# A change to a kernel

A Trainium2 kernel in raw Bass. Each change is traced through the code before it is run; then its result is given, and at the end why.

## The inputs

From the reference program:

~~~python
D_MODEL = 2048
BATCH = 1
SEQ = 256
DEPTH = 1
D_MIX = D_MODEL
HEAD_DIM = 128
ATT_HEADS = (D_MIX // 2) // HEAD_DIM
D_ATT = ATT_HEADS * HEAD_DIM
D_RNN = D_MIX - D_ATT
RNN_BLOCKS = 8
RNN_BLOCK = D_RNN // RNN_BLOCKS
CONV_WIDTH = 4
LRU_C = 8.0
Q_BLOCK = 128
COL_Q = 0
COL_K = COL_Q + D_ATT
COL_V = COL_K + D_ATT
COL_F = COL_V + D_ATT
COL_RX = COL_F + ATT_HEADS
COL_RG = COL_RX + D_RNN
D_IN_PROJ = COL_RG + D_RNN
N_GROUPS = 4
EXPERTS_PER_GROUP = 8
N_EXPERTS = N_GROUPS * EXPERTS_PER_GROUP
TOP_K_INNER = 2
D_EXPERT = D_MODEL // 8
D_PLE = 256
FORGET_BIAS_INIT = 2.0
EPS = 1e-6
N_HEADS_DIFF = 6
N_HEADS_MOBA = 4
N_HEADS_DIL = 6
N_SELF_HEADS = N_HEADS_DIFF + N_HEADS_MOBA + N_HEADS_DIL
W_DIFF = N_HEADS_DIFF * HEAD_DIM
W_MOBA = N_HEADS_MOBA * HEAD_DIM
W_DIL = N_HEADS_DIL * HEAD_DIM
MIX_WIDTH = W_DIFF + W_MOBA + W_DIL
DIFF_QK_DIM = HEAD_DIM // 2
MOBA_BLOCK = 256
MOBA_TOPK = 3
MOBA_Q_CHUNK = 64
DIL_PAIRS = ((128, 1), (512, 4), (2048, 16))
N_MEM = 256
def setup_inputs(seed=0):
    out = dict(first_inputs(seed))
    for name, value in second_inputs(seed + 1).items():
        if name != "x":
            out[name + "_2"] = value
    return out
def setup_inputs(seed=0):
    import zlib
    import numpy as np
    out = dict(_drawn_inputs(seed))
    spreads = {}
    factors = {'mix_norm': 3.053,
     'q_norm': 5.334,
     'k_norm': 5.74,
     'b_rec_gate': 8.0,
     'b_in_gate': 8.0,
     'ple_norm': 8.0,
     'g_mix_2': 3.879,
     'diff_lambda_2': 5.557,
     'diff_subln_2': 6.719,
     'g_cross_2': 8.0,
     'g_mem_2': 8.0,
     'g_ffn_2': 4.649,
     'conv_b_2': 31.081,
     'g_final_2': 7.756}
    for name, (base, spread) in spreads.items():
        noise = np.random.default_rng([zlib.crc32(name.encode()), seed]).standard_normal(out[name].shape)
        drawn = base * np.exp(spread * noise) if base else spread * noise
        out[name] = __import__('jax').numpy.asarray(drawn.astype(out[name].dtype))
    for name, factor in factors.items():
        out[name] = (out[name] * factor).astype(out[name].dtype)
    return out
~~~

## The kernel

This version passes the check below. Parts that the changes do not touch are left out, as marked.

~~~python
import math
from contextlib import ExitStack
import numpy as np
import concourse.bass as bass
from concourse import mybir
F32 = mybir.dt.float32
F32R = mybir.dt.float32r
BF16 = mybir.dt.bfloat16
I32 = mybir.dt.int32
ALU = mybir.AluOpType
ACT = mybir.ActivationFunctionType
AX_X = mybir.AxisListType.X
P = 128
S = 256
TT = S // P
D = 2048
KT = D // P
HEADS1 = 8
RNN_T = 8
N_GROUPS, PER_GROUP = 4, 8
N_EXPERTS = N_GROUPS * PER_GROUP
D_EXPERT = 256
D_PLE = 256
N_DIFF, N_MOBA, N_DIL = 6, 4, 6
# ... lines 25 to 34 left out
SLOTS = 64
PAIRS = N_EXPERTS // 2
# ... lines 37 to 54 left out
END2 = tuple(sum(8 if b[0] == VAL else 4 for b in BLOCKS2[:i + 1]) for i in range(len(BLOCKS2)))
FIRST2 = 7
# ... lines 57 to 62 stand in the diff
NORM2 = 8
V_GAIN = 0
# ... lines 65 to 70 left out
DIFF_SCALE = 64 ** -0.5
HEAD_SCALE = 128 ** -0.5
class Count:
    def __init__(self):
        self.n, self.i, self.per, self.end = 0, None, 0, 0
    def enter(self, i, per, start=0):
        self.i, self.per, self.first, self.start = i, per, self.n, start
# ... lines 78 to 80 left out
    def at(self, k=0, div=1, mul=1):
        v = (self.n + k) // div * mul
        if self.i is None:
            return v
        assert self.per % div == 0
        turn = self.per // div * mul
        return self.i * turn + (v - self.start * turn)
def program(nc, I, out):
    ctx = ExitStack()
    with ctx:
        def sb(name, shape, dt=F32):
            return ctx.enter_context(nc.sbuf_tensor(name, shape, dt))
        def sem(name):
            return ctx.enter_context(nc.semaphore(name))
        h = sb("h", [P, TT, D])
        vec = sb("vec", [P, N_VEC])
        ident = sb("ident", [P, P])
        mean = sb("mean", [P, P])
# ... lines 99 to 104 stand in the diff
        sp8 = sb("sp8", [P, RNN_T])
        lru_t = sb("lru_t", [P, 6, RNN_T])
        qg = sb("qg", [P, 2])
        pick = sb("pick", [P, 16])
        stat = sb("stat", [P, 2, 4])
# ... lines 110 to 112 left out
        def at(name, kb, shape, dt=F32):
            off = int(kb * 1024)
            assert off + (2 if dt == BF16 else 4) * int(np.prod(shape[1:])) <= size, (name, off, shape, size)
            return nc.alloc_sbuf_tensor_at(name, shape, dt, offset=base + off)
# ... lines 117 to 121 left out
        xh, xl = xhl[:, 0, :, :], xhl[:, 1, :, :]
        xg = at("xg", 64, [P, 2, KT, 2 * P])
        xT = at("xT", 64, [P, KT, S])
        ring_size = 96 * 1024
        base, size = base + ring_size, size - ring_size
        hs = at("hs", 0, [P, TT, D])
# ... lines 128 to 171 left out
        key = at("key", 20, [P, TT, N_EXPERTS])
        desc = at("desc", 20.5, [P, TT, N_EXPERTS])
        desc4 = at("desc4", 21, [P, TT, N_GROUPS])
        g_sh = at("g_sh", 21.25, [P, TT, N_GROUPS])
        g_e = at("g_e", 21.5, [P, TT, N_GROUPS])
# ... lines 177 to 188 stand in the diff
        tri = at("tri", 23, [P, P])
        iota = at("iota", 90.75, [P, SLOTS])
        G = at("G", 23, [P, TT, N_EXPERTS * SLOTS], BF16)
        GT = at("GT", 31, [P, 2, S], F32R)
        taken = at("taken", 22.625, [P, TT, N_EXPERTS], BF16)
        pos = at("pos", 91, [P, TT, N_EXPERTS])
# ... lines 195 to 204 left out
        sg = at("sg", 69, [P, 2, 256])
        hid = at("hid", 71, [P, 2, 256])
        hid_t = at("hid_t", 16, [P, 2, P])
        ov_w = at("ov_w", 49, [P, KT, 256])
        phl = at("phl", 33, [P, 2, KT, S], F32R)
# ... lines 210 to 217 stand in the diff
        bias = at("bias", 48, [P, N_SELF, S])
        mem = at("mem", 64, [P, TT, D])
# ... lines 220 to 246 left out
        tp = [ctx.enter_context(nc.psum_tensor(f"tp{b}", [P, 512], F32)) for b in range(2)]
        ps = [ctx.enter_context(nc.psum_tensor(f"ps{b}", [P, 512], F32)) for b in range(2)]
# ... lines 249 to 254 left out
        chunk_used = sem("chunk_used")
        acc_free = [sem(f"acc_free{b}") for b in range(2)]
        act_step, dve_step = sem("act_step"), sem("dve_step")
        x_in = [sem(f"x_in{i}") for i in range(4)]
        vec_in, ident_in = sem("vec_in"), sem("ident_in")
# ... lines 260 to 266 stand in the diff
        f_split, f_done, f_z, f_y, f_abs, c_ready = (sem(n) for n in
                                                     ("f_split", "f_done", "f_z", "f_y", "f_abs", "c_ready"))
# ... lines 269 to 275 left out
        pt_mm, pt_copy, o_mm, o_hi, o_lo = sem("pt_mm"), sem("pt_copy"), sem("o_mm"), sem("o_hi"), sem("o_lo")
        o_sq = sem("o_sq")
# ... lines 278 to 288 stand in the diff
        w_ready, y_hi, y_ready = sem("w_ready"), sem("y_hi"), sem("y_ready")
        ov_list, ov_in, ov_pe, ov_act, ov_dve = (sem(n) for n in ("ov_list", "ov_in", "ov_pe", "ov_act", "ov_dve"))
        p_in, pT_ready, gate_ready = sem("p_in"), sem("pT_ready"), sem("gate_ready")
        half_done = sem("half_done")
# ... lines 293 to 304 left out
        def _(sp):
            n = Count()
            def load(pieces):
                r = n.n % RING
                if n.n >= RING:
                    sp.wait_ge(chunk_used, n.at(1 - RING))
# ... lines 311 to 328 left out
            for c in range(RING):
                if c < 4:
                    for t in range(TT):
                        sp.dma_start(h[:, t, c * 512:(c + 1) * 512],
                                     I["x"][0, t * P:(t + 1) * P, c * 512:(c + 1) * 512]).then_inc(x_in[c], 16)
# ... lines 334 to 446 left out
        def _(pool):
            pool.dma_start(ident[:, :], I["ident"]).then_inc(ident_in, 16)
            pool.dma_start(vec[:, :], I["vec"]).then_inc(vec_in, 16)
            pool.wait_ge(n_tp, 3)
            pool.dma_start(lamv[:, :, :], I["diff_lambda_2"].broadcast_to((P, 4, 64))).then_inc(lam_in, 16)
            pool.dma_start(tab[:, :], I["rel_bias_table_2"]).then_inc(small_in, 16)
            pool.dma_start(onehot[:, :], I["onehot"]).then_inc(small_in, 16)
            pool.dma_start(addend[:, :], I["addend"]).then_inc(small_in, 16)
            pool.dma_start(iscale[:, :], I["iscale"]).then_inc(small_in, 16)
            pool.wait_ge(b_f, 1)
            pool.dma_start(frev_d, frev[:, :]).then_inc(b_out, 16)
            pool.dma_start(w_rec[:, :, :], I["w_rec_gate"][0].rearrange("n i j -> i n j")).then_inc(gates_in, 16)
            pool.dma_start(w_ing[:, :, :], I["w_in_gate"][0].rearrange("n i j -> i n j")).then_inc(gates_in, 16)
            pool.wait_ge(consts, 1)
            pool.dma_start(f_raw[:, 0:KT * 8], I["w_f"]).then_inc(late_in, 16)
            pool.dma_start(negsel[:, :, :], I["negsel"]).then_inc(late_in, 16)
            pool.dma_start(causal[:, :], I["causal"]).then_inc(late_in, 16)
            pool.wait_ge(gate_mm, RNN_T)
            pool.memset(rt_raw[:, KT * N_ROUTER:], 0.0).then_inc(rt_pad, 1)
            pool.dma_start(rt_raw[:, 0:KT * N_ROUTER], I["w_router"]).then_inc(rt_in, 16)
            pool.wait_ge(b_out, 16)
            pool.dma_start(skew_d, frev_d.rearrange("u (a m) -> u a m", a=1).broadcast_to((N_SELF, P, 384))).then_inc(b_rows, 16)
            pool.wait_ge(o_lo, HEADS1)
            pool.wait_ge(rnn_lo, 2)
            pool.dma_start(pT[:, :, :], I["pT"]).then_inc(p_in, 16)
            pool.dma_start(desc[:, :, :], I["desc"]).then_inc(moe_in, 16)
# ... lines 473 to 489 stand in the diff
            pool.wait_ge(a_lo, FF_T // 2)
            pool.wait_ge(a_hi, FF_T // 2)
            pool.dma_start(gfin[:, :], I["g_final_2"].rearrange("(a n) -> a n", a=1).broadcast_to((P, D))).then_inc(gf_in, 16)
# ... lines 493 to 525 left out
        def pair_cols(g):
            return slice(g * P, g * P + P)
# ... lines 528 to 536 stand in the diff
            norms = Count()
            spreads = Count()
            def three(o, wh, wl, ah_, al_, first, last, weights_stationary):
# ... lines 540 to 565 left out
            def feature_chunk(o, ahl, c):
# ... lines 567 to 570 left out
                mm.then_inc(chunk_used, 1)
# ... lines 572 to 578 left out
            def wide_features(ahl, before, first=0):
# ... lines 580 to 592 left out
                for c, w in ahead:
                    half(w, c, 1).then_inc(chunk_used, 1)
# ... lines 595 to 617 left out
            def tokens(operand, chunks=KT // 2, before=None):
                o = take()
                for c in range(chunks):
                    if before:
                        before(c)
                    token_chunk(o, operand, c, chunks)
            def current(k):
                return xh[:, k, :], xl[:, k, :]
            def norm_step(src, k, g):
                if 8 * k + g >= 2:
                    pe.wait_ge(n_lo, 8 * k + g - 1)
                for j in range(2):
                    f = slice((2 * g + j) * P, (2 * g + j + 1) * P)
                    for t in range(TT):
                        mm = pe.transpose(tp[g % 2][:, j * S + t * P:j * S + t * P + P], src[:, t, f], ident[:, :])
                mm.then_inc(n_tp, 1)
# ... lines 634 to 643 left out
            def leading(src, there=lambda g: None, rows=True, idle=0, there_after=None, made=0, begin=0):
                k = norms.n
                norms.n += 1
                def before(c):
                    now = made + 2 * (c - begin)
                    for g in range(now, now + 2) if made <= now < 8 else ():
                        there(g)
                        norm_step(src, k, g)
                    if c == 0:
                        run_in(idle)
                        if there_after:
                            there_after()
                    pe.wait_ge(n_lo, 8 * k + c + 1)
                    if c == 7 and rows:
                        spread_rows()
                return before
            def beside(src, there):
                k = norms.n
                norms.n += 1
                def before(c):
# ... lines 664 to 666 left out
            def added_before(ago=4):
                at_block = bl.n
                def there(g):
                    if g % 2 == 0:
                        q = at_block - ago + g // 2
                        pe.wait_ge(acc_free[q % 2], q // 2 + 1)
                return there
            def scored(a, s, operands, scores_extra=None):
                A = AT[a]
# ... lines 676 to 689 left out
            def turned(a, u):
                A = AT[a]
# ... lines 692 to 699 left out
            def valued(a, u, v):
                A = AT[a]
# ... lines 702 to 714 left out
            def attend(a, operands, values, scores_extra=None, fill=lambda s, half: None, ready=lambda s, half: None):
                N = AT[a]["units"]
# ... lines 717 to 796 left out
            def mix1(k):
                if k < HEADS1:
                    return o1[:, 0, k, :], o1[:, 1, k, :]
                return rnn_h[:, k - HEADS1, :], rnn_l[:, k - HEADS1, :]
            def mix1_ready(c):
                if c < HEADS1 // 2:
# ... lines 803 to 812 stand in the diff
                    before(k // 2)
                w = slice(k * N_ROUTER, k * N_ROUTER + P)
                mm = three(ps[0][:, 0:S], rt_hi[:, w], rt_lo[:, w], xh[:, k, :], xl[:, k, :], k == 0, k == KT - 1, True)
            mm.then_inc(rt_mm, 1)
            pe.wait_ge(rt_copy, 1)
# ... lines 818 to 826 stand in the diff
            pe.matmul(ps[0][:, 32:64], tri_b[:, :], taken[:, 1, :], start=False, stop=True, skip_group_check=True)
# ... lines 828 to 841 stand in the diff
                o = use()
# ... lines 843 to 849 left out
            def scatter(g, k):
# ... lines 851 to 855 left out
                pe.matmul(o[:, :], GT[:, g % 2, q], yl[:, cs], start=False, stop=True, skip_group_check=True).then_inc(t_done, 1)
            def transpose(g):
                pe.wait_ge(hid_ready, g + 1)
# ... lines 859 to 866 left out
            def weights():
                o = use()
                for g in range(PAIRS):
                    for m in range(3 * TT):
                        mm = pe.matmul(o[:, 2 * g:2 * g + 2], G[:, m % TT, pair_cols(g)], c3[:, m // TT, m % TT, 2 * g:2 * g + 2],
                                       start=m == 0, stop=m == 3 * TT - 1, skip_group_check=True)
                mm.then_inc(t_done, 1)
            def gate_up(g, c):
# ... lines 875 to 890 stand in the diff
            def down(g, j):
                step = STEPS * g + 4 + j
                s0 = GROUP[step % STEP]
                if j == 0:
                    pe.wait_ge(hid_lo, g + 1)
# ... lines 896 to 901 left out
                for c in range(2):
                    for b in range(2):
                        for e in range(2):
                            r = slice(64 * e, 64 * e + 64)
                            n5 = slice(b * 512, b * 512 + 512)
                            mm = pe.matmul(acc[c][r, n5], hid_t[:, j, r], mw[:, s0 + 2 * e + c, n5], start=j == 0, stop=j == 1,
                                           skip_group_check=True)
                mm.then_inc(w_used, 1)
# ... lines 910 to 915 stand in the diff
                if g < PAIRS - 2:
# ... lines 917 to 919 left out
            for g in range(PAIRS):
# ... lines 921 to 936 left out
            with pe.If(count > 0):
                pe.wait_ge(y_ready, 2 * PAIRS)
                after_steps(pe)
                for k in range(KT // 2):
                    if k >= 2:
                        pe.wait_ge(ov_act, k - 1)
# ... lines 943 to 949 left out
                pe.wait_ge(ov_act, KT // 2)
# ... lines 951 to 973 left out
            def last_scatter(k):
                pe.wait_ge(y_ready, 2 * (PAIRS - 1) + (1 if k < 4 else 2))
# ... lines 976 to 1080 left out
            made = Count()
# ... lines 1082 to 1109 left out
        def _(act):
# ... lines 1111 to 1114 left out
            norms, rows = Count(), Count()
# ... lines 1116 to 1123 left out
            def consume(k):
                for _ in range(k):
                    split(AHEAD)
                    n.n += 1
            def own(ins):
                ins.then_inc(act_step, 1)
                steps.n += 1
# ... lines 1131 to 1140 left out
            def norm_part(hi, g):
                k = norms.n
                act.wait_ge(n_tp, 8 * k + g + 1)
                for j in range(2):
                    kt = 2 * g + j
                    o = act.activation(hi[:, kt, :], tp[g % 2][:, j * S:(j + 1) * S], ACT.Copy,
                                       scale=col(V_GAIN + k * KT + kt))
                o.then_inc(n_hi, 1)
# ... lines 1149 to 1161 left out
            def exps(a, s):
                A = AT[a]
                sneg, e, _ = A["t"]
# ... lines 1165 to 1175 left out
            def copied(a, u):
                A = AT[a]
# ... lines 1178 to 1183 left out
            def attend(a, outputs, beside):
                N = AT[a]["units"]
# ... lines 1186 to 1261 left out
            act.activation(z_y[:, :], z_n[:, :], ACT.Exp, scale=-1.0).then_inc(f_y, 1)
            act.wait_ge(ms_mm, 1)
            act.activation(inv[:, :], ps[0][0:8, :], ACT.Sqrt, bias=eps[0:8, 0:1]).then_inc(ms_root, 1)
            consume(1)
            act.wait_ge(inv_ready, 1)
            act.activation(inv_h[:, :], inv[:, :], ACT.Copy).then_inc(inv_hi, 1)
            consume(11)
            bl.n += 2
            def out1(u):
                act.wait_ge(o_mm, u + 1)
                act.activation(o1[:, 0, u, :], bank(AT[0], "outs", u)[:, 0:S], ACT.Copy).then_inc(o_hi, 1)
# ... lines 1273 to 1283 left out
            act.activation(rnn_h[:, 0:6, :], gel[:, 0:6, :], ACT.Copy).then_inc(rnn_hi, 1)
            gelu(slice(6, 8), 1)
            act.wait_ge(rnn_ready, 2)
            act.activation(rnn_h[:, 6:8, :], gel[:, 6:8, :], ACT.Copy).then_inc(rnn_hi, 1)
            consume(8)
            act.wait_ge(rt_in, 16)
            act.wait_ge(rt_pad, 1)
            act.activation(rt_hi[:, :], rt_raw[:, :], ACT.Copy).then_inc(rt_e, 1)
# ... lines 1292 to 1311 stand in the diff
                               ACT.Copy).then_inc(acc_free[bl.n % 2], 1)
                bl.n += 1
# ... lines 1314 to 1322 left out
            tu = Count()
            def quad_slots(q):
# ... lines 1325 to 1333 stand in the diff
                act.wait_ge(w_used, STEPS * (g + 1))
                for b in range(2):
# ... lines 1336 to 1351 stand in the diff
                if g < PAIRS - 2:
                    gathered(g // 2 + 1, g % 2 * 4 + q)
                tu.n += 1 if g else 0
            for g in range(PAIRS):
                if g:
                    evict(g - 1)
                moved(g, 0)
                moved(g, 1)
# ... lines 1360 to 1366 stand in the diff
                transposed(g)
                moved(g, 3)
                if g % 2 and g // 2 + 2 < PAIRS // 2:
                    quad_slots(g // 2 + 2)
            n.end = N_CHUNKS
            count = act.value_load(over_i[0:1, 0:1], min_val=0, max_val=MAX_OVER)
            act.wait_ge(w_used, STEPS * PAIRS - STEP + 2)
            split(0)
            split(1)
            evict(PAIRS - 1)
            with act.If(count > 0):
# ... lines 1378 to 1385 stand in the diff
                    act.wait_ge(ov_dve, i * OV_DVE + OV_DVE)
            split(2)
            split(3)
            for b in range(4):
                if b == 0:
                    lead(h, hs[:, 0, :], lambda: act.wait_ge(last_added, 8), ph)
                    act.wait_ge(n_inv, rows.n)
# ... lines 1393 to 1399 left out
                act.wait_ge(chunk_used, n.n)
                act.wait_ge(acc_free[b % 2], bl.n // 2)
                for t in range(TT):
                    o = act.activation(gate[:, b % 2, t * 512:(t + 1) * 512], acc[bl.n % 2][:, t * 512:(t + 1) * 512], ACT.Sigmoid,
                                       scale=rstd2[:, (rows.n - 1) % 2, t:t + 1])
# ... lines 1405 to 1414 left out
            def out2(u):
                q, k = tiles2(u)
                act.wait_ge(o_mm, HEADS1 + u + 1)
                if u < N_DIFF:
                    act.wait_ge(o_lo, HEADS1 + u + 1)
                    act.activation(qk2[:, k, :], qk2[:, q, :], ACT.Square).then_inc(o_sq, 1)
                else:
                    act.activation(qkr[:, k, :], bank(AT[1], "outs", u)[:, 0:S], ACT.Copy).then_inc(o_hi, 1)
            def beside_heads(s, half):
# ... lines 1424 to 1429 left out
                if half == 0 and 1 <= g <= N_DIFF // 2:
                    act.wait_ge(qk_ready, 8 + g)
                    act.activation(qkr[:, N_DIFF + 2 * g - 2:N_DIFF + 2 * g, :], qk2[:, 2 * g - 2:2 * g, :], ACT.Copy).then_inc(rnn_hi, 1)
# ... lines 1433 to 1500 left out
        def _(dve):
# ... lines 1502 to 1505 left out
            norms, rows, spreads = Count(), Count(), Count()
# ... lines 1507 to 1513 left out
            def consume(k):
                for _ in range(k):
                    split(AHEAD)
                    n.n += 1
            def own(ins):
                ins.then_inc(dve_step, 1)
                steps.n += 1
            def mine():
                dve.wait_ge(dve_step, steps.at())
# ... lines 1523 to 1559 left out
            def norm_part(hi, lo, g):
                k = norms.n
                dve.wait_ge(n_hi, 8 * k + g + 1)
                for j in range(2):
                    kt = 2 * g + j
                    o = dve.scalar_tensor_tensor(lo[:, kt, :], tp[g % 2][:, j * S:(j + 1) * S],
                                                 col(V_GAIN + k * KT + kt), hi[:, kt, :], ALU.mult, ALU.subtract)
                o.then_inc(n_lo, 1)
# ... lines 1568 to 1579 left out
            def add_block(cols):
                b = bl.n % 2
                dve.wait_ge(acc_free[1 - b], bl.at(1, 2))
                hh = h[:, :, cols]
# ... lines 1584 to 1603 left out
            def attend(a, bias_of, scale_of, outputs, fill=lambda s: None, late=False):
                A = AT[a]
                comps, N = A["comps"], A["units"]
                first = [sum(comps[:u]) for u in range(N)]
# ... lines 1608 to 1801 left out
            dve.tensor_tensor_scan(c_cum[0:8, :], z_1[:, :], z_f[:, :], 0.0, ALU.mult, ALU.add).then_inc(c_ready, 1)
# ... lines 1803 to 1806 left out
            dve.tensor_tensor(inv_l[:, :], inv[:, :], inv_h[:, :], ALU.subtract).then_inc(inv_lo, 1)
# ... lines 1808 to 1820 left out
            def out1(u):
                dve.wait_ge(o_hi, u + 1)
                dve.tensor_tensor(o1[:, 1, u, :], bank(AT[0], "outs", u)[:, 0:S], o1[:, 0, u, :], ALU.subtract).then_inc(o_lo, 1)
# ... lines 1824 to 1827 left out
            def low(tiles, part):
                dve.wait_ge(rnn_hi, part)
                dve.tensor_tensor(rnn_l[:, tiles, :], gel[:, tiles, :], rnn_h[:, tiles, :], ALU.subtract).then_inc(rnn_lo, 1)
# ... lines 1831 to 1843 left out
            low(slice(0, 6), 1)
# ... lines 1845 to 1851 stand in the diff
                if b == 2:
                    dve.wait_ge(rt_e, 2)
# ... lines 1854 to 1876 stand in the diff
            dve.wait_ge(rt_read, 1)
            def per(k, like):
                return r_s[:, k, :].unsqueeze(2).to_broadcast(like)
# ... lines 1880 to 1892 left out
            dve.tensor_tensor(g_sh[:, :, :], gl, per(0, [P, TT, N_GROUPS]), ALU.subtract).then_inc(rt_read, 1)
# ... lines 1894 to 1903 left out
            first_max(oh1[:, :, :], 2, em[:, :, :], key[:, :, :], desc[:, :, :], N_EXPERTS)
            own(dve.scalar_tensor_tensor(em[:, :, :], oh1[:, :, :], -3e38, em[:, :, :], ALU.mult, ALU.add))
            mine()
            first_max(oh2[:, :, :], 4, em[:, :, :], key[:, :, :], desc[:, :, :], N_EXPERTS)
            dve.tensor_tensor(r_s[:, 6, :], r_s[:, 4, :], r_s[:, 2, :], ALU.subtract).then_inc(rt_read, 1)
# ... lines 1909 to 1914 stand in the diff
            mine()
# ... lines 1916 to 1921 left out
            own(dve.tensor_tensor(comb[:, :, :], oh1[:, :, :], per(10, [P, TT, N_EXPERTS]), ALU.mult))
# ... lines 1923 to 1953 stand in the diff
            mine()
            own(dve.tensor_tensor_scan(over[:, 2, :], over[:, 3, :], over[:, 1, :], 0.0, ALU.mult, ALU.add))
# ... lines 1956 to 1965 left out
            own(dve.tensor_tensor(over_eq[:, :, :], over_eq[:, :, :], iota[:, 0:N_EXPERTS].unsqueeze(1).to_broadcast(wide), ALU.mult))
            mine()
            own(dve.tensor_reduce(over_f[:, 1:MAX_OVER + 2], over_eq[:, :, :], AX_X, ALU.add))
            mine()
# ... lines 1970 to 1984 stand in the diff
                mine()
                dve.sem_inc(t_read[b], 1)
                dve.sem_inc(w_ready, 1)
                tu.n += 1
            def evict(g):
                for b in range(2):
                    dve.wait_ge(y_hi, 2 * g + b + 1)
                    cs = slice(b * 1024, (b + 1) * 1024)
                    dve.scalar_tensor_tensor(yl[:, cs], acc[b][:, :], w_slot[:, g:g + 1], yh[:, cs], ALU.mult,
                                             ALU.subtract).then_inc(y_ready, 1)
# ... lines 1995 to 2001 left out
            for g in range(PAIRS):
                if g:
                    evict(g - 1)
# ... lines 2005 to 2011 stand in the diff
                tu.n += 1
                moved(g, 3)
            n.end = N_CHUNKS
# ... lines 2015 to 2019 left out
            with dve.If(count > 0):
                after_steps(dve)
                with dve.Fori(0, count) as i:
                    ex = dve.value_load(over_i[0:1, bass.ds(i + 1, 1)], min_val=0, max_val=N_EXPERTS - 1)
                    dve.wait_ge(ov_pe, i * OV_PE + (OV_X + 2))
                    dve.wait_ge(ov_act, i * OV_ACT + (OV_X + 1))
                    dve.tensor_tensor(hid.rearrange("p a b -> p (a b)"), sg.rearrange("p a b -> p (a b)"), ps[1][:, :],
                                      ALU.mult).then_inc(ov_dve, 1)
                    for k in range(8):
                        dve.wait_ge(ov_pe, i * OV_PE + (OV_X + 3 + k))
                        hh = h[:, k % 2, k // 2 * 512:k // 2 * 512 + 512]
                        dve.scalar_tensor_tensor(hh, acc[0][:, k % 2 * 512:k % 2 * 512 + 512], combo[:, k % 2, bass.ds(ex, 1)], hh,
                                                 ALU.mult, ALU.add).then_inc(ov_dve, 1)
                    dve.wait_ge(ov_dve, i * OV_DVE + OV_DVE)
            def last_adds(first):
                for k in range(first, first + 2):
                    dve.wait_ge(last_done, k + 1)
                    hh = h[:, k % 2, k // 2 * 512:k // 2 * 512 + 512]
                    dve.tensor_tensor(hh, last_sum[k], hh, ALU.add).then_inc(last_added, 1)
# ... lines 2039 to 2050 left out
            def ple_block(cols, b):
# ... lines 2052 to 2070 left out
                hh = h[:, :, cols]
# ... lines 2072 to 2087 left out
            def projected():
                kind, t, _, _ = BLOCKS2[ev.n]
# ... lines 2090 to 2259 left out
def _constants():
# ... lines 2261 to 2274 left out
    scale = np.array([DIFF_SCALE] * N_DIFF + [HEAD_SCALE] * (N_MOBA + N_DIL), np.float64)
# ... lines 2276 to 2290 left out
def kernel(**inputs):
# ... lines 2292 to 2305 left out
    def rows(x):
# ... lines 2307 to 2319 left out
~~~

## The check

Each version is built for the chip and then run in the instruction-level simulator with its race detector on. The run must end, and the outputs must be finite and agree with the reference within bounds. A version can fail by a data race, a semaphore race, a deadlock, NaN or inf, wrong values, a read of memory that it has not written, or a refusal by the build. The simulator fills memory that was never written with NaN and refuses most reads of bytes that still belong to an earlier tile. The race detector takes semaphore waits and drains, with what follows from them, as order. Queue order serves between TensorE's matmuls and transposes, except in the row-tile case below; on another engine it does not order a compute instruction's write after an earlier compute instruction's read, whatever the distance. It also counts as data races, when nothing orders them, two engines on one PSUM bank and 32-partition quadrant, reads included; two matmuls from different row tiles of one tiling mode into one bank and quadrant; and two Pool instructions in which different Q7 cores both read or both write the same 16 partitions, the cores being counted from each operand's start partition. A wait on an engine's compute instruction covers its earlier compute instructions. Most reads of SBUF or PSUM bytes last written under another tensor's name are refused, padding included.

## Change 1, to the kernel above

~~~diff
--- before.py
+++ after.py
@@ -57,6 +57,7 @@
 FILL2 = (6, 6, 6, 6, 6, 6, 5, 5, 7, 7, 4, 4, 4, 4, 5, 2, 2, 2)
 LAG2 = 3
 MADE2 = 6
+MADE1 = 6
 TURN3 = (3, 4, 5, 6)
 SCORES2 = {0: 0, 2: 1, 4: 4, 6: 7, 8: 9, 10: 12, 12: 14, 14: 16}
 VALUES2 = {0: 2, 4: 5, 6: 10, 12: 17}
@@ -99,6 +100,7 @@
         eps = sb("eps", [P, 1])
         warm = sb("warm", [P, 1])
         lam = sb("lam", [P, 8])
+        gain_q = sb("gain_q", [P, KT])
         ss = sb("ss", [P, TT])
         rms = sb("rms", [P, TT])
         rstd2 = sb("rstd2", [P, 2, TT])
@@ -177,12 +179,10 @@
         g_oh = at("g_oh", 21.75, [P, TT, N_GROUPS])
         g_key = at("g_key", 22, [P, TT, N_GROUPS])
         r_s = at("r_s", 22.25, [P, 12, TT])
-        xs = at("xs", 33, [P, TT, KT, P])
         x_lo = at("x_lo", 33, [P, TT, KT, P], F32R)
         x_hi = at("x_hi", 49, [P, TT, KT, P], F32R)
         g_quad = at("g_quad", 65, [P, 2, TT, 2 * P], F32R)
         ident_r = at("ident_r", 89, [P, P], F32R)
-        g_row = at("g_row", 82, [P, D])
         ident_b = at("ident_b", 90, [P, P], BF16)
         ones_b = at("ones_b", 90.25, [P, P], BF16)
         tri_b = at("tri_b", 90.5, [P, P], BF16)
@@ -210,8 +210,8 @@
         ph, pl = phl[:, 0, :, :], phl[:, 1, :, :]
         upb = at("upb", 73, [P, TT, D])
         pT = at("pT", 24, [P, 2, S])
-        pT_h = at("pT_h", 26, [P, 2, S], F32R)
-        pT_l = at("pT_l", 28, [P, 2, S], F32R)
+        pT_h = at("pT_h", 69, [P, 2, S], F32R)
+        pT_l = at("pT_l", 71, [P, 2, S], F32R)
         gate = at("gate", 65, [P, 2, 1024])
         qk2 = at("qk2", 0, [P, 32, S])
         v2 = at("v2", 32, [P, TT, N_SELF * P])
@@ -260,7 +260,7 @@
         small_in, lam_in, gates_in, late_in = sem("small_in"), sem("lam_in"), sem("gates_in"), sem("late_in")
         consts = sem("consts")
         n_ss0, n_ss1, n_rms = sem("n_ss0"), sem("n_ss1"), sem("n_rms")
-        n_inv, n_diag, n_rows = sem("n_inv"), sem("n_diag"), sem("n_rows")
+        n_inv, n_diag = sem("n_inv"), sem("n_diag")
         n_tp, n_hi, n_lo = sem("n_tp"), sem("n_hi"), sem("n_lo")
         n_spread = sem("n_spread")
         lam_y, lam_dot, lam_e = sem("lam_y"), sem("lam_dot"), sem("lam_e")
@@ -278,11 +278,10 @@
         rt_in, rt_split, rt_mm, rt_copy, rt_tp, rt_read, rt_e = (sem(n) for n in
                                                                  ("rt_in", "rt_split", "rt_mm", "rt_copy", "rt_tp", "rt_read", "rt_e"))
         silu_ready, hid_ready, hid_lo = sem("silu_ready"), sem("hid_ready"), sem("hid_lo")
-        moe_in, xs_ready, xh_ready, xl_ready, quad_ready = (sem(n) for n in (
-            "moe_in", "xs_ready", "xh_ready", "xl_ready", "quad_ready"))
+        moe_in, xh_ready, xl_ready, quad_ready = (sem(n) for n in ("moe_in", "xh_ready", "xl_ready", "quad_ready"))
         taken_ready, rank_mm, slots_ready = sem("taken_ready"), sem("rank_mm"), sem("slots_ready")
         t_done = sem("t_done")
-        t_read = [sem(f"t_read{b}") for b in range(2)]
+        t_read = [sem(f"t_read{b}") for b in range(3)]
         last_done, last_added = sem("last_done"), sem("last_added")
         w_in_g = [sem(f"w_in_g{r}") for r in range(STEP)]
         w_used = sem("w_used")
@@ -473,17 +472,14 @@
             pool.dma_start(desc4[:, :, :], I["desc4"]).then_inc(moe_in, 16)
             pool.dma_start(tri[:, :], I["tri"]).then_inc(moe_in, 16)
             pool.dma_start(iota[:, :], I["iota"]).then_inc(moe_in, 16)
-            pool.dma_start(g_row[:, :], I["ffn_norm"].broadcast_to((P, D))).then_inc(moe_in, 16)
-            pool.wait_ge(moe_in, 80)
-            for t in range(TT):
-                pool.wait_ge(n_rows, t + 1)
-                pool.tensor_tensor(xs[:, t, :, :].rearrange("p k q -> p q k"), hs[:, t, :].rearrange("p (q k) -> p q k", k=KT),
-                                   g_row.rearrange("p (q k) -> p q k", k=KT), ALU.mult).then_inc(xs_ready, 1)
+            pool.dma_start(gain_q[:, :], I["ffn_norm"].rearrange("a (p k) -> (a p) k", k=KT)).then_inc(moe_in, 16)
             pool.wait_ge(b_rows, 16)
             pool.wait_ge(acc_free[0], PLE_END[0])
             pool.wait_ge(acc_free[1], PLE_END[1])
             diagonals = bass.AP(tensor=skew_d.tensor, offset=P - 1, ap=[[383, P], [P * 384, N_SELF], [1, S]])
+            pool.wait_ge(half_done, 2)
             pool.dma_start(bias[:, :, :], diagonals).then_inc(b_in, 16)
+            pool.wait_ge(o_mm, HEADS1 + 1)
             for t in range(TT):
                 pool.dma_start(mem[:, t, :], I["mem_2"][0, t * P:(t + 1) * P, :]).then_inc(mem_in, 16)
             pool.wait_ge(af_ready, FF_T // 2)
@@ -528,9 +524,12 @@
         x_k = [x_hi, x_lo]
         USES = 8 * PAIRS + 4 * (PAIRS - 2) + PAIRS + 1
         last_sum = [tp[0][:, :], tp[1][:, :], ps[0][:, :], ps[1][:, :], acc[1][:, 0:512], acc[1][:, 512:1024], ps[0][:, :], ps[1][:, :]]
+        slots_tp = [tp[0], tp[1], ps[1]]
+        def read_times(b, uses):
+            return (uses + 2 - b) // 3
         def after_steps(dve_or_act):
-            for b in range(2):
-                dve_or_act.wait_ge(t_read[b], (USES + 1 - b) // 2)
+            for b in range(3):
+                dve_or_act.wait_ge(t_read[b], read_times(b, USES))
         @block.tensor
         def _(pe):
             n, bl = Count(), Count()
@@ -803,10 +802,16 @@
                     pe.wait_ge(o_lo, 2 * c + 2)
                 else:
                     pe.wait_ge(rnn_lo, 1 if c < KT // 2 - 1 else 2)
+            added1 = added_before(0)
+            def beside_mix(c):
+                if c < MADE1:
+                    added1(c)
+                    norm_step(h, norms.n, c)
             tokens(mix1, before=mix1_ready)
-            for _ in range(3):
-                tokens(mix1)
-            before = leading(h, added_before(), rows=False)
+            tokens(mix1)
+            tokens(mix1)
+            tokens(mix1, before=beside_mix)
+            before = leading(h, added1, rows=False, made=MADE1, begin=4)
             pe.wait_ge(rt_split, 1)
             for k in range(KT):
                 if k % 2 == 0:
@@ -818,9 +823,11 @@
             for t in range(TT):
                 mm = pe.transpose(ps[1][:, t * P:t * P + P], lgT[:, t * P:t * P + P], ident[:, :])
             mm.then_inc(rt_tp, 1)
+            def embedding(k):
+                return pT_h[:, k, :], pT_l[:, k, :]
             pe.wait_ge(pT_ready, 1)
-            for _ in range(4):
-                tokens(lambda k: (pT_h[:, k, :], pT_l[:, k, :]), 1)
+            tokens(embedding, 1)
+            tokens(embedding, 1)
             pe.wait_ge(taken_ready, 1)
             pe.matmul(ps[0][:, 0:32], tri_b[:, :], taken[:, 0, :], start=True, stop=True, skip_group_check=True)
             pe.matmul(ps[0][:, 32:64], ones_b[:, :], taken[:, 0, :], start=True, stop=False, skip_group_check=True)
@@ -828,14 +835,16 @@
             pe.matmul(ps[0][:, 64:96], ones_b[:, :], taken[:, 0, :], start=True, stop=False, skip_group_check=True)
             pe.matmul(ps[0][:, 64:96], ones_b[:, :], taken[:, 1, :], start=False, stop=True,
                       skip_group_check=True).then_inc(rank_mm, 1)
+            tokens(embedding, 1)
+            tokens(embedding, 1)
             tu = Count()
             gathered = []
             def use():
-                b = tu.n % 2
-                if tu.n >= 2:
-                    pe.wait_ge(t_read[b], tu.n // 2)
+                b = tu.n % 3
+                if tu.n >= 3:
+                    pe.wait_ge(t_read[b], tu.n // 3)
                 tu.n += 1
-                return tp[b]
+                return slots_tp[b]
             def gather(q, k):
                 if k == 0:
                     pe.wait_ge(quad_ready, q + 1)
@@ -875,16 +884,16 @@
                 step = STEPS * g + c
                 s0 = GROUP[step % STEP]
                 if c == 0:
-                    for b in range(2):
-                        pe.wait_ge(t_read[b], (gathered[g // 2] + 1 - b) // 2)
-                    if g >= 2:
-                        pe.wait_ge(hid_ready, g - 1)
+                    for b in range(3):
+                        pe.wait_ge(t_read[b], read_times(b, gathered[g // 2]))
+                    if g:
+                        pe.wait_ge(hid_ready, g)
                 pe.wait_ge(w_in_g[step % STEP], w_landed(step))
                 for k in range(4):
                     for e in range(2):
                         r = slice(64 * e, 64 * e + 64)
                         x_e = xg[:, g // 2 % 2, 4 * c + k, g % 2 * P + 64 * e:g % 2 * P + 64 * e + 64]
-                        mm = pe.matmul(ps[g % 2][r, :].rearrange("p (a n) -> p a n", a=2), x_e,
+                        mm = pe.matmul(ps[0][r, :].rearrange("p (a n) -> p a n", a=2), x_e,
                                        mw[:, s0 + 2 * e:s0 + 2 * e + 2, k * 256:(k + 1) * 256], start=c == 0 and k == 0,
                                        stop=c == 3 and k == 3, skip_group_check=True)
                 mm.then_inc(w_used, 1)
@@ -910,6 +919,7 @@
             pe.wait_ge(xl_ready, TT)
             for k in range(8):
                 gather(0, k)
+            pe.wait_ge(slots_ready, 2)
             def move(g, q):
                 if g:
                     scatter(g - 1, 2 * q)
@@ -1292,20 +1302,23 @@
             consume(8)
             act.wait_ge(p_in, 16)
             act.activation(pT_h[:, :, :], pT[:, :, :], ACT.Copy).then_inc(rt_e, 1)
-            consume(16)
+            consume(8)
+            for g in range(MADE1):
+                consume(1)
+                norm_part(xh, g)
+            consume(8 - MADE1)
             bl.n += 4
-            norm_part(xh, 0)
-            norm_part(xh, 1)
+            for g in range(MADE1, KT // 2):
+                norm_part(xh, g)
+            norms.n += 1
             h_done()
             norm_rows(h, hs[:, 0, :])
-            for g in range(2, KT // 2):
-                norm_part(xh, g)
-            norms.n += 1
-            for t in range(TT):
-                act.wait_ge(xs_ready, t + 1)
-                act.activation(x_hi[:, t, :, :], xs[:, t, :, :], ACT.Copy).then_inc(xh_ready, 1)
             act.wait_ge(rt_mm, 1)
             act.activation(lgT[:, :], ps[0][:, 0:S], ACT.Copy).then_inc(rt_copy, 1)
+            act.wait_ge(n_inv, rows.n)
+            for t in range(TT):
+                act.activation(x_hi[:, t, :, :], h[:, t, :].rearrange("p (q k) -> p k q", k=KT), ACT.Copy,
+                               scale=rstd2[:, 1, t:t + 1]).then_inc(xh_ready, 1)
             def embedded(b):
                 act.wait_ge(chunk_used, n.n + 1)
                 act.activation(upb[:, :, b * 512:(b + 1) * 512], acc[bl.n % 2][:, :].rearrange("p (t n) -> p t n", t=TT),
@@ -1325,9 +1338,11 @@
                 act.activation(g_quad[:, q % 2, :, :], G[:, :, q * 2 * P:(q + 1) * 2 * P], ACT.Copy).then_inc(quad_ready, 1)
             def gathered(q, k):
                 act.wait_ge(t_done, tu.n + 1)
-                b = tu.n % 2
-                act.activation(xg[:, q % 2, 2 * k:2 * k + 2, :].rearrange("p a b -> p (a b)"), tp[b][:, :],
-                               ACT.Copy).then_inc(t_read[b], 1)
+                b = tu.n % 3
+                for j in range(2):
+                    o = act.activation(xg[:, q % 2, 2 * k + j, :], slots_tp[b][:, j * 2 * P:(j + 1) * 2 * P], ACT.Copy,
+                                       scale=gain_q[:, 2 * k + j:2 * k + j + 1])
+                o.then_inc(t_read[b], 1)
                 tu.n += 1
             def evict(g):
                 act.wait_ge(w_ready, 1)
@@ -1336,16 +1351,18 @@
                     act.activation(yh[:, b * 1024:(b + 1) * 1024], acc[b][:, :], ACT.Copy,
                                    scale=w_slot[:, g:g + 1]).then_inc(y_hi, 1)
             def transposed(g):
-                b = tu.n % 2
+                b = tu.n % 3
                 act.wait_ge(t_done, tu.n + 1)
-                act.activation(hid_t[:, :, :].rearrange("p a b -> p (a b)"), tp[b][:, 0:S], ACT.Copy).then_inc(hid_lo, 1)
-                act.activation(GT[:, g % 2, :], tp[b][:, S:2 * S], ACT.Copy).then_inc(t_read[b], 1)
+                act.activation(hid_t[:, :, :].rearrange("p a b -> p (a b)"), slots_tp[b][:, 0:S], ACT.Copy).then_inc(hid_lo, 1)
+                act.activation(GT[:, g % 2, :], slots_tp[b][:, S:2 * S], ACT.Copy).then_inc(t_read[b], 1)
                 tu.n += 1
             act.wait_ge(slots_ready, 1)
             quad_slots(0)
             quad_slots(1)
+            act.wait_ge(moe_in, 80)
             for k in range(8):
                 gathered(0, k)
+            act.wait_ge(slots_ready, 2)
             act.wait_ge(ov_list, 1)
             def moved(g, q):
                 tu.n += 1 if g else 0
@@ -1360,7 +1377,7 @@
                 act.wait_ge(w_used, STEPS * g + 4)
                 if g >= 2:
                     act.wait_ge(hid_ready, g - 1)
-                act.activation(sg[:, g % 2, :], ps[g % 2][:, 0:256], ACT.Silu).then_inc(silu_ready, 1)
+                act.activation(sg[:, g % 2, :], ps[0][:, 0:256], ACT.Silu).then_inc(silu_ready, 1)
                 moved(g, 2)
                 if g == 0:
                     tu.n += 1
@@ -1378,8 +1395,10 @@
                 after_steps(act)
                 for k in range(KT // 2):
                     act.wait_ge(ov_pe, k + 1)
-                    act.activation(xT[:, 2 * k:2 * k + 2, :].rearrange("p a b -> p (a b)"), tp[k % 2][:, :],
-                                   ACT.Copy).then_inc(ov_act, 1)
+                    for j in range(2):
+                        o = act.activation(xT[:, 2 * k + j, :], tp[k % 2][:, j * S:(j + 1) * S], ACT.Copy,
+                                           scale=gain_q[:, 2 * k + j:2 * k + j + 1])
+                    o.then_inc(ov_act, 1)
                 with act.Fori(0, count) as i:
                     act.wait_ge(ov_pe, i * OV_PE + (OV_X + 1))
                     act.activation(sg.rearrange("p a b -> p (a b)"), ps[0][:, :], ACT.Silu).then_inc(ov_act, 1)
@@ -1845,7 +1864,13 @@
             gated(slice(6, 8), 2)
             low(slice(6, 8), 2)
             for b in range(4):
-                consume(8)
+                if b < 3:
+                    consume(8)
+                else:
+                    for g in range(MADE1):
+                        consume(1)
+                        norm_part(xh, xl, g)
+                    consume(8 - MADE1)
                 if b == 1:
                     dve.wait_ge(rt_e, 1)
                     dve.tensor_tensor(rt_lo[:, :], rt_raw[:, :], rt_hi[:, :], ALU.subtract).then_inc(rt_split, 1)
@@ -1854,23 +1879,16 @@
                     dve.tensor_tensor(pT_l[:, :, :], pT[:, :, :], pT_h[:, :, :], ALU.subtract).then_inc(pT_ready, 1)
                 dve.wait_ge(chunk_used, n.n)
                 add_block(slice(b * 512, b * 512 + 512))
-            norm_part(xh, xl, 0)
-            norm_part(xh, xl, 1)
+            for g in range(MADE1, KT // 2):
+                norm_part(xh, xl, g)
+            norms.n += 1
             h_done()
             norm_rows(h, hs[:, 1, :], spread=False)
-            dve.wait_ge(n_inv, rows.n)
-            for t in range(TT):
-                dve.tensor_scalar(hs[:, t, :], h[:, t, :], rstd2[:, 1, t:t + 1], None, ALU.mult).then_inc(n_rows, 1)
-            for g in range(2, KT // 2):
-                norm_part(xh, xl, g)
-            norms.n += 1
             dve.wait_ge(moe_in, 80)
             own(dve.memset(ones_b[:, :], 1.0))
             own(dve.tensor_copy(ident_b[:, :], ident[:, :]))
             own(dve.tensor_copy(tri_b[:, :], tri[:, :]))
-            for t in range(TT):
-                dve.wait_ge(xh_ready, t + 1)
-                dve.tensor_tensor(x_lo[:, t, :, :], xs[:, t, :, :], x_hi[:, t, :, :], ALU.subtract).then_inc(xl_ready, 1)
+            dve.wait_ge(n_inv, rows.n)
             dve.wait_ge(rt_tp, 1)
             lg_ps = ps[1][:, 0:S].rearrange("p (t n) -> p t n", t=TT)[:, :, 0:N_ROUTER]
             dve.tensor_tensor(lg[:, :, :], lg_ps, by_token(1, N_ROUTER), ALU.mult).then_inc(rt_read, 1)
@@ -1909,6 +1927,25 @@
             own(dve.tensor_tensor(taken[:, :, :], oh1[:, :, :], oh2[:, :, :], ALU.add))
             mine()
             dve.sem_inc(taken_ready, 1)
+            def slot_columns(first, end):
+                for t in range(TT):
+                    like = [P, end - first, SLOTS]
+                    own(dve.tensor_tensor(G[:, t, first * SLOTS:end * SLOTS].rearrange("p (e s) -> p e s", s=SLOTS),
+                                          pos[:, t, first:end].unsqueeze(2).to_broadcast(like),
+                                          iota[:, :].unsqueeze(1).to_broadcast(like), ALU.is_equal))
+            dve.wait_ge(rank_mm, 1)
+            rank = ps[0][:, 0:64].rearrange("p (t e) -> p t e", t=TT)
+            own(dve.scalar_tensor_tensor(pos[:, :, :], rank, 1.0, taken[:, :, :], ALU.add, ALU.mult))
+            mine()
+            own(dve.tensor_scalar(pos[:, :, :], pos[:, :, :], -1.0, None, ALU.add))
+            mine()
+            slot_columns(0, 8)
+            mine()
+            dve.sem_inc(slots_ready, 1)
+            for t in range(TT):
+                dve.wait_ge(xh_ready, t + 1)
+                dve.scalar_tensor_tensor(x_lo[:, t, :, :], h[:, t, :].rearrange("p (q k) -> p k q", k=KT), rstd2[:, 1, t:t + 1],
+                                         x_hi[:, t, :, :], ALU.mult, ALU.subtract).then_inc(xl_ready, 1)
             dve.wait_ge(rt_e, 4)
             own(dve.tensor_reduce(r_s[:, 8, :], g_e[:, :, :], AX_X, ALU.add))
             own(dve.tensor_scalar(r_s[:, 9, :], r_s[:, 7, :], 1.0, None, ALU.add))
@@ -1923,31 +1960,22 @@
             own(dve.tensor_tensor(key[:, :, :], oh2[:, :, :], per(11, [P, TT, N_EXPERTS]), ALU.mult))
             mine()
             own(dve.tensor_tensor(comb[:, :, :], comb[:, :, :], key[:, :, :], ALU.add))
-            mine()
-            consume(4)
-            dve.wait_ge(chunk_used, n.n)
-            bl.n += 4
-            dve.wait_ge(rank_mm, 1)
-            rank = ps[0][:, 0:64].rearrange("p (t e) -> p t e", t=TT)
-            own(dve.scalar_tensor_tensor(pos[:, :, :], rank, 1.0, taken[:, :, :], ALU.add, ALU.mult))
             own(dve.tensor_scalar(combo[:, :, :], rank, float(SLOTS), None, ALU.is_ge))
             own(dve.tensor_copy(over[:, 0, :], ps[0][:, 64:96]))
             mine()
-            own(dve.tensor_scalar(pos[:, :, :], pos[:, :, :], -1.0, None, ALU.add))
             own(dve.tensor_tensor(combo[:, :, :], combo[:, :, :], comb[:, :, :], ALU.mult))
             own(dve.tensor_copy(c3[:, 0, :, :], comb[:, :, :]))
             mine()
-            for t in range(TT):
-                own(dve.tensor_tensor(G[:, t, :].rearrange("p (e s) -> p e s", e=N_EXPERTS),
-                                      pos[:, t, :].unsqueeze(2).to_broadcast([P, N_EXPERTS, SLOTS]),
-                                      iota[:, :].unsqueeze(1).to_broadcast([P, N_EXPERTS, SLOTS]), ALU.is_equal))
             own(dve.tensor_tensor(c_rest[:, :, :], comb[:, :, :], c3[:, 0, :, :], ALU.subtract))
             mine()
             own(dve.tensor_copy(c3[:, 1, :, :], c_rest[:, :, :]))
             mine()
             own(dve.tensor_tensor(c3[:, 2, :, :], c_rest[:, :, :], c3[:, 1, :, :], ALU.subtract))
+            slot_columns(8, N_EXPERTS)
             mine()
             dve.sem_inc(slots_ready, 1)
+            consume(4)
+            bl.n += 4
             own(dve.tensor_copy(ident_r[:, :], ident[:, :]))
             own(dve.tensor_scalar(over[:, 1, :], over[:, 0, :], float(SLOTS), None, ALU.is_gt))
             own(dve.memset(over[:, 3, :], 1.0))
@@ -1970,15 +1998,15 @@
             dve.tensor_copy(over_i[:, :], over_f[:, :]).then_inc(ov_list, 1)
             tu = Count()
             def scattered(k):
-                b = tu.n % 2
+                b = tu.n % 3
                 dve.wait_ge(t_done, tu.n + 1)
                 hh = h[:, k % 2, k // 2 * 512:k // 2 * 512 + 512]
-                dve.tensor_tensor(hh, tp[b][:, :], hh, ALU.add).then_inc(t_read[b], 1)
+                dve.tensor_tensor(hh, slots_tp[b][:, :], hh, ALU.add).then_inc(t_read[b], 1)
                 tu.n += 1
             def slot_weights():
-                b = tu.n % 2
+                b = tu.n % 3
                 dve.wait_ge(t_done, tu.n + 1)
-                o = tp[b][:, 0:2 * PAIRS].rearrange("p (g q) -> p g q", q=2)
+                o = slots_tp[b][:, 0:2 * PAIRS].rearrange("p (g q) -> p g q", q=2)
                 for q in range(2):
                     r = slice(q * SLOTS, (q + 1) * SLOTS)
                     own(dve.tensor_copy(w_slot[r, :].unsqueeze(2), o[r, :, q:q + 1]))
@@ -2005,7 +2033,7 @@
                 moved(g, 0)
                 moved(g, 1)
                 dve.wait_ge(silu_ready, g + 1)
-                dve.tensor_tensor(hid[:, g % 2, :], sg[:, g % 2, :], ps[g % 2][:, 256:512], ALU.mult).then_inc(hid_ready, 1)
+                dve.tensor_tensor(hid[:, g % 2, :], sg[:, g % 2, :], ps[0][:, 256:512], ALU.mult).then_inc(hid_ready, 1)
                 moved(g, 2)
                 if g == 0:
                     slot_weights()
~~~

### Trace

**1. Inventory, in diff order.**
- `MADE1 = 6`; new SBUF tile `gain_q` [P,16], 64 B per partition.
- `xs` and `g_row` are dropped. `pT_h`/`pT_l` move from 26/28 to 69/71 KiB.
- `n_rows` and `xs_ready` go; `t_read` has three entries.
- Pool: the xs multiplies go, a `gain_q` load comes in, and waits on `half_done` 2 and `o_mm` 9 are added.
- `slots_tp = [tp0, tp1, ps1]`, `read_times`, `after_steps` over three.
- PE: six norm steps inside the fourth mix block; embeddings split 2+2 around rank; `use()` mod 3; gate/up always in `ps[0]`; a `slots_ready` 2 wait.
- Act: norm parts earlier, `x_hi` straight from `h`, gain applied at gather and overflow evacuation.
- DVE: norm parts earlier, `x_lo` straight from `h`, G in two parts, `consume(4)` later.

**2. Early norm steps.** With PE `bl.n` = B when `added_before(0)` is made, `there(g)` waits for block B+g//2: g=0 for B, g=2 for B+1, g=4 for B+2. Step g reads columns 256g to 256g+255, so g=0..5 covers 0..1535, which are blocks 0..2. Block 3's add writes 1536..2047, disjoint. The rest comes from `leading(..., made=6, begin=4)`: now = 6+2(c-4), so c=4 does g=6 and 7, and `there(6)` waits for block B+3. At c=0..3 now is negative or below 6, and at c=5 it is 8, so nothing repeats. `norms.n` is unchanged until `leading`, so k is the same in both.

**3. Can that interleaving lock?** PE: step 0, chunk 0, step 1, chunk 1, then step 2 waits `n_lo` 8k+1. Act and DVE each do `consume(1)` then part 0; even a split needing chunk 0 used is met, because chunk 0 precedes step 2. At c=4 block 2's add is needed; DVE issues it before its b=3 loop and it waits for block 2's chunks. Last trip c=5, then `consume(2)`. Act totals 8+8+8+6+2 = 32 consumes, as before. Closed.

**4. Gain.** x_hi[t,k,q] is h[t, 16q+k]·rstd. The gather puts q on partitions, so the factor is ffn_norm[16q+k], exactly `"a (p k) -> (a p) k"` with k=16. Output column group `2*k + j` uses `gain_q[:, 2*k + j]`. The overflow `xT` gets the same factor. Its transpose source is left out; `x_k = [x_hi, x_lo]` now holds ungained rows, consistent with the new scale. Five `moe_in` loads give 80; Act waits 80 before `gathered(0,0)`.

**5. Who orders x_hi and x_lo?** The removed xs path carried `n_rows` and `xs_ready`. Act now waits `rt_mm`, behind every mix matmul, and `n_inv` for rstd2. DVE's x_lo waits `xh_ready` t+1. The first later write of `h` is `scattered`, behind `t_done`; PE passed `wait_ge(xl_ready, TT)` first, and DVE's x_lo had waited for Act's read. An Act copy with a [P,1] scale and a DVE scalar_tensor_tensor match the forms in `norm_part`.

**6. Moved pT_h and pT_l.** Bytes 69..73 KiB are later `sg` and `hid`, and `upb` starts at 73, `g_quad` ends at 69. `sg` is written after `w_used`, behind the embeddings. G (23..31) now lands while embeddings 2 and 3 may run, but their operands have left that range. G still covers `pT` (24..26): DVE's read of it leads to `pT_ready`, PE, `rank_mm`, then the DVE write. Earlier owners of 69..73 are left out; the pT load waits `o_lo` and `rnn_lo` 2, so attention and recurrence scratch is finished.

**7. Do embeddings 2 and 3 wait on DVE's late `consume(4)`?** The tail calls `split(0)`, `split(1)`, `split(2)`, `split(3)` after `n.end = N_CHUNKS`, which implies a lead of four. So all four chunks are split when mix ends. `taken_ready` comes before DVE's `rt_e` 4 wait, so PE passes rank without Act's gates in the printed lines. Act's `embedded` calls cannot hold that up. No cycle appears.

**8. Slots.** `slot_columns(0, 8)` fills 512 columns, quads 0 and 1, each 256 wide. Act reads just those after `slots_ready` 1; the other columns are disjoint. `mine()` precedes both increments. PE waits 2 before transposes of G or `weights()` read the rest; c3's three parts are included in the second `mine()`. `combo` and `comb` also have a `mine()` before their product.

**9. PSUM handover.** First uses take tp0, tp1, ps1 without a wait. tp0/tp1: the router's c=7 waited `n_lo` 8k+8, which follows Act's `n_hi`. ps1: DVE's logits read precedes `taken_ready`. ps0: rank overwrites after `rt_copy`; DVE's `combo` and `over` reads precede `slots_ready` 2, which PE waits before `gate_up(0,0)`.

**10. Three-way counts.** Use 3 waits t_read[0]≥1, use 5 t_read[2]≥1, use 6 t_read[0]≥2. After quad 0, `read_times` of 8 uses gives 3, 3, 2: {0,3,6}, {1,4,7}, {2,5}. Total: 8 + 56 gathers, 16 transposes, 1 weights, 120 scatters = 201; (203, 202, 201)//3 = 67 each. Act and DVE both increment a bank's semaphore, but a bank's next use begins only after its previous read, so no foreign increment meets a wait.

**11. One gate/up bank.** `gate_up(g, 0)` waits `hid_ready` g. The DVE product itself waited `silu_ready`, so both ps0 readers finish and never overlap; the Trainium skill's PSUM page counts even two reads on one bank and quadrant as a collision. For g=1, down(0) precedes by step number 4 and 5 against 6, and down already needs that product. g=15 is alike. No deadlock. `last_sum` takes ps1 again: y_ready ≥ 31 follows DVE's evict(15) and Act's `y_hi`, covering all earlier slot reads.

**12. Pool waits.** `half_done`'s increments and the first use of `mem` are left out. Here the added waits can only lock, never race. `bias` is loaded before the `o_mm` 9 wait, so the first layer-2 head can have its bias. Whether `mem` is needed earlier is not visible; this remains the open risk. Space grows by 64 B; the total cannot be formed.

**13. Weighing.** No printed line yields a race, a bad count or a wrong factor. The riskiest new access is the gather into ps1; the logits read before `taken_ready` and the mod-3 `t_read` wait close it. The residual doubts are the hidden owners of 69..73 and the `half_done`/`o_mm` waits. The forecast is a pass.

Verdict before the run: it passes the check (chance of passing: 77 in 100).

### Result

The version passed the check. It also gave the right result on a Trainium2 chip.

## Why change 1 passed

A near version failed with a data race:

~~~text
RaceCondition: Single-core race (core 0)
WRITE(G_120) without proper synchronization with prior op READ(pT_h_141) which is PE instruction #1946, but this WRITE is only synchronized with PE instructions through #1938.
Prior Instruction I-4137 :  PE Matmult out=[dt.float32@acc0_set:[[1024, 128], [1, 512]]] in=[dt.float32r@wlo_50_set+2560:[[8192, 128], [1, 512]], dt.float32r@pT_h_141_set+256:[[512, 128], [1, 128]]] start_tensor_calc=False stop_tensor_calc=False tile_size=(128, 128) tile_position=(0, 0) 
[cut]
~~~

From that version to this one:

~~~diff
--- before.py
+++ after.py
@@ -211,6 +211,6 @@
         upb = at("upb", 73, [P, TT, D])
         pT = at("pT", 24, [P, 2, S])
-        pT_h = at("pT_h", 26, [P, 2, S], F32R)
-        pT_l = at("pT_l", 28, [P, 2, S], F32R)
+        pT_h = at("pT_h", 69, [P, 2, S], F32R)
+        pT_l = at("pT_l", 71, [P, 2, S], F32R)
         gate = at("gate", 65, [P, 2, 1024])
         qk2 = at("qk2", 0, [P, 32, S])
~~~

The dangerous place is G. It occupies 23 to 31 KiB, and before the change DVE wrote it only after `consume(4)` and `dve.wait_ge(chunk_used, n.n)`, so all four embedding blocks had finished. The change removes that wait, puts two `tokens(embedding, 1)` calls after `rank_mm`, and lets DVE write G after `dve.wait_ge(rank_mm, 1)`. That wait covers PE work only up to the rank matmuls.

With `pT_h` at 26, its second half, `pT_h[:, 1, :]`, is 27 to 28 KiB. `slot_columns(0, 8)` for t=1 writes 512 bf16 columns from 27 KiB, the same 1024 bytes. The near version's message names this: a write of G against a read of `pT_h_141_set+256`, PE instruction #1946, with the write ordered only through #1938. The write is that first t=1 part, since no other `slot_columns` write covers those bytes.

`pT_h = at("pT_h", 69, ...)` and `pT_l = at("pT_l", 71, ...)` take both operands out of G's range. In their new place, `sg` and `hid` are first written behind `w_used` and `silu_ready`, after PE has passed the embeddings. `pT` stays under G, but its readers precede `pT_ready`, which PE awaits before `rank_mm`.

The rule comes from the check and the message: a wait on a PE compute instruction covers it and PE's earlier compute instructions, never later ones.

The trace in hindsight. The forecast was right. Step 6 decided it: G lands while the last two embeddings may run, and "their operands have left that range". It did not name the removed `chunk_used` wait that had protected the old addresses. The recount gives the same 201 uses, 67 per bank, 32 Act consumes and 64 B. Step 7's lead of four chunks was inferred, since the body of `split` is left out; step 11's step numbers rest on the unprinted `STEPS`; earlier owners of 69 to 73 KiB and the increments of `half_done` are also left out. The pass settles the doubts about those owners and about the added Pool waits for the simulator, and the chip run gave the right result too.

To carry over. When matmuls are moved behind the signal that releases another engine's write, and a later wait is dropped, compare the byte ranges of their operands with that write; the earlier signal does not cover them.
